# A change to a kernel

A Trainium2 kernel in Tile. Each change is traced through the code before it is run; then its result is given, and at the end why.

## The inputs

From the reference program:

~~~python
D_MODEL = 2048
BATCH = 1
SEQ = 256
DEPTH = 1
CHUNK = 64
EPS = 1e-6
MIX_WIDTH = D_MODEL
SSD_HEAD_DIM = 64
SSD_INNER = MIX_WIDTH // 2
SSD_HEADS = SSD_INNER // SSD_HEAD_DIM
SSD_GROUPS = 2
SSD_STATE = 128
SSD_CONV = 4
SSD_CONV_DIM = SSD_INNER + 2 * SSD_GROUPS * SSD_STATE
FOX_HEAD_DIM = 64
FOX_INNER = MIX_WIDTH - SSD_INNER
FOX_HEADS = FOX_INNER // FOX_HEAD_DIM
Q_BLOCK = 128
PEER_HEADS = 8
PEER_N_KEYS = 128
PEER_N_EXPERTS = PEER_N_KEYS * PEER_N_KEYS
PEER_KEY_DIM = 256
PEER_TOPK = 16
PEER_TOKEN_BLOCK = 128
IN_SPLITS = (SSD_INNER, SSD_CONV_DIM, SSD_HEADS, FOX_INNER, FOX_INNER, FOX_INNER, FOX_HEADS)
IN_PROJ_DIM = sum(IN_SPLITS)
N_MEM = 256
HEAD_DIM = 128
N_ATTN_HEADS = 8
ATTN_WIDTH = N_ATTN_HEADS * HEAD_DIM
CONV_CH = D_MODEL // 2
MIX_WIDTH_2 = ATTN_WIDTH + CONV_CH
IN_WIDTH = 3 * ATTN_WIDTH + 2 * CONV_CH
CONV_K = 31
MOBA_BLOCK = 256
MOBA_TOPK = 3
Q_CHUNK = 64
N_BUCKETS = 32
MAX_DISTANCE = 2048
N_CROSS_HEADS = 4
CROSS_HEAD_DIM = 128
def setup_inputs(seed=0):
    out = dict(first_inputs(seed))
    for name, value in second_inputs(seed + 1).items():
        if name != "x":
            out[name + "_2"] = value
    return out
def setup_inputs(seed=0):
    import zlib
    import numpy as np
    out = dict(_drawn_inputs(seed))
    spreads = {}
    factors = {'g_mix_2': 5.426,
     'conv_b_2': 3.152,
     'conv_ln_g_2': 5.822,
     'conv_ln_b_2': 6.466,
     'g_cross_2': 8.0,
     'g_mem_2': 8.0,
     'g_mlp_2': 9.465,
     'g_final_2': 7.911}
    for name, (base, spread) in spreads.items():
        noise = np.random.default_rng([zlib.crc32(name.encode()), seed]).standard_normal(out[name].shape)
        drawn = base * np.exp(spread * noise) if base else spread * noise
        out[name] = __import__('jax').numpy.asarray(drawn.astype(out[name].dtype))
    for name, factor in factors.items():
        out[name] = (out[name] * factor).astype(out[name].dtype)
    return out
~~~

## The kernel

This version passes the check below. Parts that the changes do not touch are left out, as marked.

~~~python
import math
from collections import deque
from contextlib import ExitStack
import numpy as np
import concourse.bass as bass
from concourse import mybir
F32 = mybir.dt.float32
F32R = mybir.dt.float32r
F16 = mybir.dt.float16
U32 = mybir.dt.uint32
AF = mybir.ActivationFunctionType
OP = mybir.AluOpType
AX = mybir.AxisListType
PSUM = bass.MemoryType.PSUM
DRAM = bass.MemoryType.DRAM
P = 128
T = 256
D = 2048
KD = D // P
EPS = 1e-6
NEG = -1e30
GSCALE = 2.0 ** 15
RATES = (2, 4, 1, 1.2, 1, 2, 2, 2, 3, 6, 6, 6)
VEC = {}
_o = 0
for _n, _w in (
    ("ln1", 16), ("ln2", 16), ("lnf", 16), ("g_mix", 16), ("g_cross", 16), ("g_mem", 16),
    ("g_mlp", 16), ("ssd_norm", 8), ("conv_w", 48), ("conv_b", 12), ("conv_w2", 248),
    ("conv_b2", 8), ("ln_g2", 8), ("ln_b2", 8), ("dtf_b", 32), ("a_log", 16), ("d_skip", 16),
):
    VEC[_n] = (_o, _o + _w)
    _o += _w
NVEC = _o
CON = {}
_o = 0
for _n, _w in (
    ("ident", 128), ("tri", 128), ("ones", 128), ("mask_qk", 256), ("mask_kq", 128),
    ("iota", 128),
):
    CON[_n] = (_o, _o + _w)
    _o += _w
NCON = _o
def build(tc, A, out):
    nc = tc.nc
    mm = nc.tensor.matmul
    es = ExitStack()
    with es:
        const = es.enter_context(tc.tile_pool(name="const", bufs=1))
        main = es.enter_context(tc.tile_pool(name="main", bufs=1))
        wp = es.enter_context(tc.tile_pool(name="wstream", bufs=3))
        ps = es.enter_context(tc.tile_pool(name="psum", bufs=2, space=PSUM))
        dram = es.enter_context(tc.tile_pool(name="dram", bufs=1, space=DRAM))
        lanes = [deque(), deque()]
        turn = [0]
        def later(gen, lane=0):
            lanes[lane].append(gen)
        credit = [0.0]
        def step(n=1):
            if n > 0:
                credit[0] += n
                n = int(credit[0])
                credit[0] -= n
            while n and (lanes[0] or lanes[1]):
                turn[0] ^= 1
                lane = lanes[turn[0]]
                if lane:
                    if next(lane[0], lanes) is lanes:
                        lane.popleft()
                    else:
                        n -= 1
        soon = deque()
        def flush(n=1):
            while n and soon:
                if next(soon[0], soon) is soon:
                    soon.popleft()
                else:
                    n -= 1
        def drain():
            flush(-1)
            step(-1)
        def load_w(src, kt=4, n=512):
            raw = wp.tile([P, 4, 512], F32, name="raw", bufs=3)
            nc.sync.dma_start(raw[:, :kt, :n], src)
            return raw
        def split_w(raw, k0, kt=2, n=512):
            hi = wp.tile([P, 2, 512], F32R, name="whi", bufs=3)
            lo = wp.tile([P, 2, 512], F32R, name="wlo", bufs=3)
            nc.scalar.copy(hi[:, :kt, :n], raw[:, k0 : k0 + kt, :n])
            nc.vector.tensor_sub(
                lo[:, :kt, :n], raw[:, k0 : k0 + kt, :n], hi[:, :kt, :n].bitcast(F32)
            )
            return hi, lo
        def gemm_block(xh, xl, ks, src, evac, rate=2):
            acc = [ps.tile([P, 512], F32, name="acc%d" % t) for t in range(2)]
            n = len(ks)
            for g in range(0, n, 4):
                raw = load_w(src(g // 4))
                for k0 in range(0, 4, 2):
                    hi, lo = split_w(raw, k0)
                    for k in range(2):
                        kk = ks[g + k0 + k]
                        first = g + k0 + k == 0
                        last = g + k0 + k == n - 1
                        for t in range(2):
                            tsl = slice(t * P, t * P + P)
                            mm(acc[t], xh[:, kk, tsl], hi[:, k], start=first, stop=False)
                            mm(acc[t], xh[:, kk, tsl], lo[:, k], start=False, stop=False)
                            mm(acc[t], xl[:, kk, tsl], hi[:, k], start=False, stop=last)
                    flush()
                step(rate)
            after = evac(acc)
            if after is not None:
                next(after)
                soon.append(after)
        def new_hT():
            h = main.tile([P, KD, T], F32R, name="hTh", tag="hTh", bufs=2)
            l = main.tile([P, KD, T], F32R, name="hTl", tag="hTl", bufs=2)
            return h, l
        def scratch(shape, tag):
            return main.tile(shape, F32, name="scr", tag=tag, bufs=2)
        def tp_tile():
            return ps.tile([P, 512], F32, name="tp")
        def mm_tile():
            return ps.tile([P, 512], F32, name="mm")
        def tpose(src, ncols=2):
            tp = tp_tile().rearrange("p (c t) -> p c t", c=2)
            for c in range(ncols):
                for t in range(2):
                    nc.tensor.transpose(tp[:, c, t * P : t * P + P], src(c, t), ident)
            return tp
        def split_x(h, l, c0, tp, n=2, g=None):
            if g is None:
                nc.scalar.copy(h[:, c0 : c0 + n], tp[:, :n])
                nc.vector.tensor_sub(l[:, c0 : c0 + n], tp[:, :n], h[:, c0 : c0 + n].bitcast(F32))
                return
            for c in range(n):
                s = g[:, c0 + c : c0 + c + 1]
                nc.scalar.activation(h[:, c0 + c], tp[:, c], AF.Copy, scale=s)
                nc.vector.scalar_tensor_tensor(
                    l[:, c0 + c], tp[:, c], s, h[:, c0 + c].bitcast(F32), OP.mult, OP.subtract
                )
        def transpose_block(h, l, x, nb, g):
            for c2 in range(0, 4, 2):
                c = nb * 4 + c2
                tp = tpose(lambda j, t: x[:, t, (c + j) * P : (c + j + 1) * P])
                split_x(h, l, c, tp, g=g)
                yield
        def rstd_of(ss, n, name, extra=None):
            tot = main.tile([P, 2], F32, name="rtot", bufs=2)
            nc.vector.tensor_reduce(tot, ss, AX.X, OP.add)
            if extra is not None:
                nc.vector.tensor_mul(tot, tot, extra)
            nc.scalar.activation(tot, tot, AF.Sqrt, bias=epsc, scale=1.0 / n)
            r = main.tile([P, 2], F32, name=name, bufs=1)
            nc.vector.reciprocal(r, tot)
            return r
        def sq_sum(x, acc_col, n=512):
            junk = main.tile([P, 512], F16, name="junk", bufs=1)
            nc.scalar.activation(junk[:, :n], x, AF.Square, accum_out=acc_col)
        con = const.tile([P, NCON], F32)
        vec = const.tile([P, NVEC], F32)
        nc.sync.dma_start(vec, A["vecs"])
        C = {n: con[:, a:b] for n, (a, b) in CON.items()}
        V = {n: vec[:, a:b] for n, (a, b) in VEC.items()}
        ident = C["ident"]
        epsc = const.tile([P, 1], F32)
        nc.vector.memset(epsc, EPS)
        env = dict(locals())
        front(env)
        peer(env)
        second(env)
def phase_pool(tc, name, right=False):
    kw = {"side": "right" if tc.default_side == "left" else "left"} if right else {}
    return tc.tile_pool(name=name, bufs=1, reuse_waits="tile", **kw)
class NS:
    def __init__(self, d):
        self.__dict__.update(d)
def bc(ap, shape):
    return ap.to_broadcast(shape)
def front(env):
    z = NS(env)
    nc, ps, main, wp, A, tc, mm = z.nc, z.ps, z.main, z.wp, z.A, z.tc, z.mm
    V, C, ident = z.V, z.C, z.ident
    es2 = ExitStack()
    fp = es2.enter_context(phase_pool(tc, "fox", True))
    with phase_pool(tc, "ssd", True) as sp:
        xh, xl = z.new_hT()
        xT = z.scratch([P, KD, T], "hTh")
        def load_x(g):
            gs = slice(4 * g, 4 * g + 4)
            nc.sync.dma_start(xT[:, gs], A["xT"][:, gs])
            for k in range(4 * g, 4 * g + 4):
                s = V["ln1"][:, k : k + 1]
                nc.scalar.activation(xh[:, k], xT[:, k], AF.Copy, scale=s)
                nc.vector.scalar_tensor_tensor(
                    xl[:, k], xT[:, k], s, xh[:, k].bitcast(F32), OP.mult, OP.subtract
                )
        def src(nb):
            return lambda g: A["w_in"][nb, g]
        def src0(g):
            load_x(g)
            return A["w_in"][0, g]
        pre0 = []
        def evac0(acc):
            nc.sync.dma_start(z.con, A["cons"])
            for t in range(2):
                xr = z.load_w(A["x"][:, t].rearrange("p (a b) -> p a b", b=512))
                for b in range(4):
                    z.sq_sum(xr[:, b], ss[:, t, b : b + 1])
            pre0.extend(acc)
        ss = main.tile([P, 2, 4], F32, name="ss", bufs=2)
        z.gemm_block(xh, xl, range(16), src0, evac0)
        r = z.rstd_of(ss, D, "rstd1")
        r8 = main.tile([P, 2], F32, name="rstd1q")
        nc.vector.tensor_scalar_mul(r8, r, 0.125)
        mh, ml = z.new_hT()
        wdt = z.load_w(A["w_in_s"], 1)
        cat = fp.tile([P, 2, 32], F32)
        dt = sp.tile([P, 2, 16], F32)
        acc = z.mm_tile()
        for k0 in range(0, 16, 8):
            wh = wp.tile([P, 2, 512], F32R, name="whi", bufs=3)
            wl = wp.tile([P, 2, 512], F32R, name="wlo", bufs=3)
# ... lines 224 to 234 left out
        dT = sp.tile([32, T], F32)
# ... lines 236 to 243 left out
        cum = fp.tile([P, 2, 32], F32)
        cumT = fp.tile([P, 384], F32R)
        sel = fp.tile([P, 32], F32R)
        ea = sp.tile([P, 16], F32)
        def decays():
            cat2 = cat.rearrange("p a b -> p (a b)")
            e = sp.tile([P, 64], F32)
            s = sp.tile([P, 64], F32)
            s2 = sp.tile([P, 64], F32)
            pl = sp.tile([P, 64], F32)
# ... lines 254 to 270 left out
            Ae = sp.tile([P, 16], F32)
# ... lines 272 to 284 left out
            cat0 = sp.tile([P, 32], F32)
# ... lines 286 to 305 left out
        cv = sp.tile([P, 12, T], F32)
# ... lines 307 to 324 left out
        def evac_xbc(nb):
            def f(acc):
                sb = fp.tile([P, 2, 512], F32, name="pre", bufs=2)
                for t in range(2):
                    nc.scalar.activation(sb[:, t], acc[t], AF.Copy, scale=r[:, t : t + 1])
                z.later(conv(nb, sb))
            return f
# ... lines 332 to 335 left out
        sz = sp.tile([P, 2, 1024], F32)
        def evac_z(nb):
            def f(acc):
                for t in range(2):
                    nc.scalar.activation(
                        sz[:, t, nb * 512 : nb * 512 + 512], acc[t], AF.Silu, scale=r[:, t : t + 1]
                    )
            return f
        for nb in range(2):
            z.gemm_block(xh, xl, range(16), src(3 + nb), evac_z(nb))
        def ssd():
            xs = sp.tile([P, 2, 1024], F32)
            xdt = sp.tile([P, 2, 1024], F32)
# ... lines 349 to 361 left out
            Bt = sp.tile([P, 2, P], F32)
# ... lines 363 to 366 left out
            cb = sp.tile([P, 2, 2, P], F32)
# ... lines 368 to 374 left out
            ssg = sp.tile([P, 2, 2], F32)
            yield
            for g in range(2):
                gs = slice(g * 512, g * 512 + 512)
                py = [z.mm_tile() for t in range(2)]
                st = sp.tile([P, 512], F32, name="st", bufs=1)
                for hq in range(2):
                    L = sp.tile([P, 4, 2, P], F32, name="L", bufs=2)
# ... lines 383 to 399 left out
                    xd = sp.tile([P, 4, 64], F32, name="xd", bufs=2)
# ... lines 401 to 423 left out
                for t in range(2):
# ... lines 425 to 431 left out
                    if t:
                        yo = sp.tile([P, 8, 64], F32, name="yo")
# ... lines 434 to 442 left out
            rg = sp.tile([P, 2, 2], F32)
# ... lines 444 to 454 left out
        def tposed(o, sb):
            for c2 in range(0, 4, 2):
                tp = z.tpose(lambda j, t: sb[:, t, (c2 + j) * P : (c2 + j + 1) * P])
                nc.scalar.copy(o[:, c2 : c2 + 2], tp)
                yield
        env["tposed"] = tposed
        def qkv(half, pool):
            sb = {}
            def evac(n):
                def f(acc):
                    if n == "v":
                        sb[n] = pool.tile([P, 2, 512], F32, name="v_f")
                    else:
                        sb[n] = fp.tile([P, 2, 512], F32, name="pre", bufs=2)
# ... lines 469 to 473 left out
                    if n != "v":
                        sb[n] = pool.tile([P, 4, T], F32, name=n + "T")
# ... lines 476 to 480 left out
        def heads(half, qT, kT, v):
            def first(i):
# ... lines 483 to 490 left out
                yield softmax_causal(
                    z, fp, sc,
                    lambda t: (cum[:, t, 16 + h : 17 + h], OP.add, C["mask_qk"][:, P * (1 - t) :]),
                )
            def second(i, s):
                pr, j = divmod(i, 2)
                hp = slice(j * 64, j * 64 + 64)
                pt = transposed(z, fp, s)
                yield
                po = attend(z, pt, v, slice(pr * P, pr * P + P))
                c = 8 + half * 4 + pr
                nc.scalar.copy(mh[hp, c], po[hp, :T])
                nc.vector.tensor_sub(ml[hp, c], po[hp, :T], mh[hp, c].bitcast(F32))
                yield
            return two_by_two(8, first, second)
        args = qkv(0, fp)
        z.drain()
    xp = z.es.enter_context(tc.tile_pool(name="xp", bufs=1))
    x = xp.tile([P, 2, D], F32, name="x")
# ... lines 510 to 516 left out
    def res(nb, ss=None, to=None, g=None):
        sl = slice(nb * 512, nb * 512 + 512)
        def f(acc):
            for t in range(2):
                nc.vector.tensor_add(x[:, t, sl], acc[t], x[:, t, sl])
                if ss is not None:
                    z.sq_sum(x[:, t, sl], ss[:, t, nb : nb + 1])
            yield
            if to is not None:
                yield from z.transpose_block(*to, x, nb, g)
        return f
# ... lines 528 to 531 left out
    ss2 = main.tile([P, 2, 4], F32, name="ss", bufs=2)
# ... lines 533 to 538 left out
def two_by_two(n, first, second):
    prev = None
    for i in range(n + 1):
        s = None
        if i < n:
            for s in first(i):
                yield
        if i:
            yield from second(i - 1, prev)
        prev = s
def softmax_causal(z, pool, sc, bias):
    nc = z.nc
    s = pool.tile([P, 384], F32, name="s_att", bufs=3)
    mx = pool.tile([P, 2], F32, name="mx_att", bufs=2)
    sm = pool.tile([P, 2], F32, name="sm_att", bufs=2)
# ... lines 554 to 564 left out
def transposed(z, pool, s):
    tp = z.tp_tile()
    for j in range(3):
        z.nc.tensor.transpose(tp[:, j * P : j * P + P], s[:, j * P : j * P + P], z.ident)
    pt = pool.tile([P, 384], F32, name="pt_att", bufs=2)
    z.nc.scalar.copy(pt, tp[:, :384])
    return pt
def attend(z, pt, v, vs):
    po = z.mm_tile()
    z.mm(po[:, :T], v[:, 0, vs], pt[:, :T], start=True, stop=False)
    z.mm(po[:, P:T], v[:, 1, vs], pt[:, T:384], start=False, stop=True)
    return po
def peer(env):
# ... lines 578 to 581 left out
    TB = 8
    NC = 32
    es2 = ExitStack()
    rp = es2.enter_context(phase_pool(tc, "route", True))
    with phase_pool(tc, "peer") as pp:
        gsel = pp.tile([P, 2, P], F32)
        i12 = pp.tile([P, 2, 2, P], F32)
        iok = pp.tile([P, 16, 16], F16)
# ... lines 590 to 611 left out
        def top16(src, vals, idx):
            n = src.shape[-1]
            tmp = scr[:, 3, 0:T]
            nc.vector.max(vals[:, 0:8], src)
            nc.vector.max_index(idx[:, 0:8], vals[:, 0:8], src)
            nc.vector.match_replace(tmp[:, :n], vals[:, 0:8], src, -3e38)
            nc.vector.max(vals[:, 8:16], tmp[:, :n])
            nc.vector.max_index(idx[:, 8:16], vals[:, 8:16], tmp[:, :n])
        def route(h, t):
            v = rp.tile([P, 2, 16], F32, name="v_p", bufs=2)
            iu = rp.tile([P, 2, 16], U32, name="iu_p", bufs=2)
# ... lines 623 to 625 left out
            fi = rp.tile([P, 2, 16, 16], F16, name="if_p", bufs=1)
# ... lines 627 to 633 left out
            sc = rp.tile([P, 16], F32, name="sc_p", bufs=2)
            pu = rp.tile([P, 16], U32, name="pu_p", bufs=2)
# ... lines 636 to 638 left out
            ab = rp.tile([P, 2, 16], U32, name="ab_p", bufs=2)
            nc.vector.tensor_scalar(ab[:, 0], pu, 4, None, OP.logical_shift_right)
            nc.vector.tensor_scalar(ab[:, 1], pu, 15, None, OP.bitwise_and)
            abf = rp.tile([P, 2, 16], F16, name="abf_p", bufs=2)
            nc.scalar.copy(abf, ab)
            eq = rp.tile([P, 2, 16, 16], F16, name="eq_p", bufs=1)
# ... lines 645 to 653 left out
            mx = rp.tile([P, 1], F32, name="mx_p", bufs=2)
            sm = rp.tile([P, 1], F32, name="sm_p", bufs=2)
# ... lines 656 to 659 left out
        i1T = pp.tile([P, T], F16)
        i2T = pp.tile([P, T], F16)
        gh = pp.tile([P, T], F16)
        gl = pp.tile([P, T], F16)
        iota = pp.tile([P, P, TB], F16)
# ... lines 665 to 681 left out
        def gates(q, Ga, Gb, t0):
            tsl = slice(t0, t0 + TB)
            sh = [P, NC, TB]
            B = pp.tile([P, P, TB], F16, name="ohB", bufs=2)
            nc.vector.tensor_tensor(B, iota, i2T[:, tsl].unsqueeze(1).to_broadcast([P, P, TB]), OP.is_equal)
            Ao = pp.tile([P, NC, TB], F16, name="ohA", bufs=2)
            Ag = pp.tile([P, 2, NC, TB], F16, name="ohAg", bufs=2)
# ... lines 689 to 700 left out
                if q == 0:
                    nc.vector.tensor_mul(Ga[:, :, tsl], pg[:, :16], Ga[:, :, tsl])
                else:
                    nc.scalar.copy(Ga[:, :, tsl], pg[:, :16])
                nc.scalar.copy(Gb[:, :, tsl], pg[:, 16:])
                return
            pg = z.mm_tile().rearrange("p (t i) -> p t i", i=2 * NC)
            for t in range(TB):
                mm(pg[:, t], B[:, :, t], Ag[:, :, t], start=True, stop=True)
            pg = pg.rearrange("p t (a i) -> p a i t", a=2)
            for G, i0 in ((Ga, 0), (Gb, 16)):
                Gv = G[:, :, tsl]
                nc.scalar.copy(Gv, pg[:, 0, i0 : i0 + 16])
                nc.vector.tensor_add(Gv, pg[:, 1, i0 : i0 + 16], Gv)
        def up(e, evac, rate=1):
            for nb in range(4):
                def f(acc, nb=nb):
                    ge = [pp.tile([P, 512], F32, name="ge_p", bufs=3) for t in range(2)]
                    for t in range(2):
                        nc.scalar.activation(ge[t], acc[t], AF.Gelu, scale=r2[:, t : t + 1])
                    yield
                    if evac is None:
                        for t in range(2):
                            nc.sync.dma_start(a2d[:, t, nb * 512 : nb * 512 + 512], ge[t])
                        return
                    for c2 in range(0, 4, 2):
                        tp = z.tpose(lambda j, t: ge[t][:, (c2 + j) * P : (c2 + j + 1) * P])
                        evac(nb * 4 + c2, tp)
                        yield
                z.gemm_block(th, tl, range(16), lambda g: A["peer_u"][e * 4 + nb, g], f, rate)
        def add(nb):
            def f(acc):
                for t in range(2):
                    xx = x[:, t, nb * 512 : nb * 512 + 512]
                    nc.vector.scalar_tensor_tensor(xx, acc[t], 1.0 / GSCALE, xx, OP.mult, OP.add)
            return f
        def down(e, wh, wl, fin=None, rate=1):
            for nb in range(4):
                z.gemm_block(wh, wl, range(16), lambda g: A["peer_v"][e, nb, g], (fin or add)(nb), rate)
        slots = [pp.tile([P, 16, T], F32, name="G%d" % i) for i in range(3)]
        def all_gates(q):
            for t0 in range(0, T, TB):
                gates(q, slots[2 * q % 3], slots[(2 * q + 1) % 3], t0)
                yield
        def routing(nb):
            for h in range(2 * nb, 2 * nb + 2):
                for t in range(2):
                    yield from route(h, t)
            if nb == 3:
                selected()
                yield
        for nb in range(4):
            z.gemm_block(th, tl, range(16), lambda g: A["wq"][nb, g], scores(nb), RATES[0])
        a2d = z.dram.tile([P, 2, D], F32)
        for e in range(2):
            def evac0(c, tp, e=e):
                nc.scalar.copy(slots[2 * e][:, c : c + 2], tp)
            up(e, evac0, RATES[1 + e])
            if e == 0:
                z.later(all_gates(0))
        up(2, None, RATES[3])
        z.drain()
        es2.close()
        def split(src):
            wh, wl = z.new_hT()
            for c in range(0, 16, 2):
                nc.scalar.copy(wh[:, c : c + 2], src[:, c : c + 2])
                nc.vector.tensor_sub(wl[:, c : c + 2], src[:, c : c + 2], wh[:, c : c + 2].bitcast(F32))
            return wh, wl
        def product():
            for c in range(0, 16, 4):
                src = slots[1][:, c : c + 4]
                nc.vector.tensor_mul(src, src, slots[2][:, c : c + 4])
                yield
        def product2(a2):
            for c in range(0, 16, 2):
                tp = z.tpose(lambda j, t: a2[:, t, (c + j) * P : (c + j + 1) * P])
                nc.vector.tensor_mul(slots[2][:, c : c + 2], tp, slots[2][:, c : c + 2])
                yield
        wh, wl = split(slots[0])
        z.later(product())
        z.later(all_gates(1))
        down(0, wh, wl, rate=RATES[4])
        wh, wl = split(slots[1])
        a2 = pp.tile([P, 2, D], F32, name="a2", tag="G1")
        nc.sync.dma_start(a2, a2d)
        z.later(product2(a2))
        down(1, wh, wl, rate=RATES[5])
        z.drain()
        wh, wl = split(slots[2])
        slots[1] = pp.tile([P, 16, T], F32, name="G1", tag="G1")
        z.later(all_gates(2))
        down(2, wh, wl)
        def memory_norm():
            ssm = main.tile([P, 2, 4], F32, name="ssm", bufs=1)
            for t in range(2):
                mn = z.load_w(A["mem"][:, t].rearrange("p (a b) -> p a b", b=512))
                for b in range(4):
                    z.sq_sum(mn[:, b], ssm[:, t, b : b + 1])
                    yield
            env["rm"] = z.rstd_of(ssm, D, "rstdm")
        for e in range(3, 8):
            if e % 2 == 0:
                z.drain()
            wh, wl = z.new_hT()
            def evac1(c, tp, e=e, wh=wh, wl=wl):
                g = slots[e % 3][:, c : c + 2]
                nc.vector.tensor_mul(g, tp, g)
                nc.scalar.copy(wh[:, c : c + 2], g)
                nc.vector.tensor_sub(wl[:, c : c + 2], g, wh[:, c : c + 2].bitcast(F32))
            up(e, evac1)
            if e == 4:
                z.later(all_gates(3))
            if e == 6:
                z.later(memory_norm())
            if e < 7:
                down(e, wh, wl)
        z.drain()
        lnf = pp.tile([P, D], F32, name="lnf", tag="G0")
        nc.sync.dma_start(lnf, A["lnf"].partition_broadcast(P))
        sa = main.tile([P, 2, 4], F32, name="ss", bufs=2)
        sb = main.tile([P, 2, 4], F32, name="ssb", bufs=1)
        nh, nl = z.new_hT()
        def fin(nb):
            def f(acc):
                sl = slice(nb * 512, nb * 512 + 512)
                for t in range(2):
                    xx = x[:, t, sl]
                    nc.vector.scalar_tensor_tensor(xx, acc[t], 1.0 / GSCALE, xx, OP.mult, OP.add)
                    z.sq_sum(xx, sa[:, t, nb : nb + 1])
                    nc.vector.tensor_mul(xx, xx, lnf[:, sl])
                    z.sq_sum(xx, sb[:, t, nb : nb + 1])
                yield
                yield from z.transpose_block(nh, nl, x, nb, V["g_mix"])
            return f
        down(7, wh, wl, fin)
        r0 = z.rstd_of(sa, D, "rstd3")
        r0s = main.tile([P, 2], F32, name="rstd3s")
        nc.vector.tensor_mul(r0s, r0, r0)
        r1 = z.rstd_of(sb, D, "rstd4", extra=r0s)
        nc.vector.tensor_mul(r1, r1, r0)
        def scaled():
            for t in range(2):
                nc.vector.tensor_scalar_mul(x[:, t], x[:, t], r0[:, t : t + 1])
                yield
        z.soon.append(scaled())
        env["nh"], env["nl"] = nh, nl
        env["rn"] = r1
def second(env):
    z = NS(env)
    nc, ps, main, wp, A, tc, mm = z.nc, z.ps, z.main, z.wp, z.A, z.tc, z.mm
    V, C, ident, x = z.V, z.C, z.ident, z.x
    res = env["res"]
    nh, nl, r = z.nh, z.nl, z.rn
    tposed = env["tposed"]
    with phase_pool(tc, "mix2") as fp:
        mh, ml = z.new_hT()
        def src(nb):
            return lambda g: A["w_in2"][nb, g]
        ap = ExitStack()
        att = ap.enter_context(phase_pool(tc, "att2", True))
        rb = fp.tile([33, 8], F32)
        nc.vector.memset(rb[32:33], NEG)
        nc.sync.dma_start(rb[0:32], A["rel_bias"])
        scr = fp.tile([P, 2, 512], F32, name="scr", tag="uv", bufs=2)
        bk, bv = scr[:33, 0, :384], scr[:8, 1, :384]
        nc.sync.dma_start(bk, A["bucket"])
        bias = att.tile([P, 8, T], F32)
        bd = z.dram.tile([8, P, 384], F32)
        pb = z.mm_tile()
        mm(pb[:8, :384], rb, bk, start=True, stop=True)
        nc.scalar.copy(bv, pb[:8, :384])
        nc.sync.dma_start(bd, bv.unsqueeze(1).to_broadcast([8, P, 384]))
        for h in range(8):
            nc.sync.dma_start(bias[:, h], toeplitz(bd[h]))
        hc = fp.tile([P, 8, T + 30], F32, name="hc")
        nc.vector.memset(hc[:, :, :30], 0.0)
        cc = fp.tile([P, 8, T], F32, name="cc")
        def conv(half):
            for c in range(half * 4, half * 4 + 4):
                w = V["conv_w2"][:, c * 31 : c * 31 + 31]
                o = cc[:, c]
                nc.vector.tensor_scalar(o, hc[:, c, 0:T], w[:, 0:1], V["conv_b2"][:, c : c + 1], OP.mult, OP.add)
                for tap in range(1, 31):
                    nc.vector.scalar_tensor_tensor(
                        o, hc[:, c, tap : tap + T], w[:, tap : tap + 1], o, OP.mult, OP.add
                    )
                    if tap % 3 == 0:
                        yield
        def norm_conv():
            pm = z.mm_tile()
            for c in range(8):
                mm(pm[:, :T], C["ones"], cc[:, c], start=c == 0, stop=c == 7)
            mu = fp.tile([P, T], F32, name="mu")
            nc.vector.tensor_scalar_mul(mu, pm[:, :T], 1.0 / 1024)
            yield
            pv = z.mm_tile()
            for c in range(0, 8, 2):
                for j in range(2):
                    nc.vector.tensor_sub(cc[:, c + j], cc[:, c + j], mu)
                sq = fp.tile([P, 2, T], F32, name="sq", tag="ug", bufs=1)
                nc.scalar.activation(sq, cc[:, c : c + 2], AF.Square)
                for j in range(2):
                    mm(pv[:, :T], C["ones"], sq[:, j], start=c + j == 0, stop=c + j == 7)
            rv = fp.tile([P, T], F32, name="rv")
            nc.scalar.activation(rv, pv[:, :T], AF.Sqrt, bias=z.epsc, scale=1.0 / 1024)
            nc.vector.reciprocal(rv, rv)
            yield
            for c in range(8):
                nc.vector.tensor_mul(cc[:, c], cc[:, c], rv)
                nc.scalar.activation(
                    cc[:, c], cc[:, c], AF.Silu, bias=V["ln_b2"][:, c : c + 1], scale=V["ln_g2"][:, c : c + 1]
                )
                nc.scalar.copy(mh[:, 8 + c], cc[:, c])
                nc.vector.tensor_sub(ml[:, 8 + c], cc[:, c], mh[:, 8 + c].bitcast(F32))
                if c % 2:
                    yield
        for half in range(2):
            uv = fp.tile([P, 2, 512], F32, name="uv", bufs=2)
            ug = fp.tile([P, 2, 512], F32, name="ug", bufs=1)
            def ev(acc, uv=uv):
                for t in range(2):
                    nc.scalar.activation(uv[:, t], acc[t], AF.Copy, scale=r[:, t : t + 1])
            def eg(acc, half=half, uv=uv, ug=ug):
                for t in range(2):
                    nc.scalar.activation(ug[:, t], acc[t], AF.Sigmoid, scale=r[:, t : t + 1])
                    nc.vector.tensor_mul(uv[:, t], uv[:, t], ug[:, t])
                yield
                yield from tposed(hc[:, half * 4 : half * 4 + 4, 30:], uv)
                z.later(conv(half))
                if half:
                    z.later(norm_conv())
            z.gemm_block(nh, nl, range(16), src(half * 2), ev, RATES[6])
            z.gemm_block(nh, nl, range(16), src(half * 2 + 1), eg, RATES[6])
        def qkv(half):
            sb = {}
            def evac(n):
                def f(acc):
                    if n == "v":
                        pre = sb[n] = att.tile([P, 2, 512], F32, name="v_m", bufs=2)
                    else:
                        pre = fp.tile([P, 2, 512], F32, name="uv", bufs=2)
                    for t in range(2):
                        nc.scalar.activation(pre[:, t], acc[t], AF.Copy, scale=r[:, t : t + 1])
                    yield
                    if n != "v":
                        sb[n] = att.tile([P, 4, T], F32, name=n + "T", bufs=2)
                        yield from tposed(sb[n], pre)
                return f
            for i, n in enumerate("qkv"):
                z.gemm_block(nh, nl, range(16), src(4 + 3 * half + i), evac(n), RATES[7 + half])
            return half, sb["q"], sb["k"], sb["v"]
        sc8 = 128 ** -0.5
        def heads(half, qT, kT, v):
            def first(j):
                h = half * 4 + j
                sc = z.mm_tile()
                for t in range(2):
                    o, n = t * P, (t + 1) * P
                    mm(sc[:, o : o + n], qT[:, j, t * P : t * P + P], kT[:, j, :n], start=True, stop=True)
                yield
                yield softmax_causal(z, att, sc, lambda t: (sc8, OP.mult, bias[:, h, P * (1 - t) :]))
            def second(j, s):
                h = half * 4 + j
                pt = transposed(z, att, s)
                yield
                po = attend(z, pt, v, slice(j * P, j * P + P))
                nc.scalar.copy(mh[:, h], po[:, :T])
                nc.vector.tensor_sub(ml[:, h], po[:, :T], mh[:, h].bitcast(F32))
                yield
            return two_by_two(4, first, second)
        args = qkv(0)
        z.later(heads(*args), 1)
        args = qkv(1)
        z.later(heads(*args), 1)
        while len(z.lanes[1]) > 1:
            z.step()
        for nb in range(4):
            z.gemm_block(mh, ml, range(4), lambda g: A["w_out2"][nb, 0], res(nb), RATES[9])
        meh, mel = z.new_hT()
        def load_mem(g):
            mT = fp.tile([P, 4, T], F32, name="mT", tag="uv", bufs=2)
            nc.sync.dma_start(mT, A["memT"][:, 4 * g : 4 * g + 4])
            for c in range(4):
                k = 4 * g + c
                s = V["g_mem"][:, k : k + 1]
                nc.scalar.activation(meh[:, k], mT[:, c], AF.Copy, scale=s)
                nc.vector.scalar_tensor_tensor(
                    mel[:, k], mT[:, c], s, meh[:, k].bitcast(F32), OP.mult, OP.subtract
                )
            return A["w_c"][1, g]
        ctile = {}
        def ev(n, rs):
            def f(acc):
                sb = fp.tile([P, 2, 512], F32, name="c_" + n, tag="uv", bufs=2)
                for t in range(2):
                    nc.scalar.activation(sb[:, t], acc[t], AF.Copy, scale=rs[:, t : t + 1])
                yield
                if n == "v":
                    ctile[n] = sb
                    return
                o = fp.tile([P, 4, T], F32, name="c_T" + n, tag={"q": "uv", "k": "ug"}[n], bufs={"q": 2, "k": 1}[n])
                ctile[n] = o
                yield from tposed(o, sb)
            return f
        z.gemm_block(meh, mel, range(16), load_mem, ev("k", z.rm), RATES[10])
        while z.lanes[1]:
            z.step()
        ap.close()
        cp = ap.enter_context(phase_pool(tc, "cross", True))
        for nb in range(4):
            z.gemm_block(mh, ml, range(4, 8), lambda g: A["w_out2"][nb, 1], res(nb), RATES[11])
        z.drain()
        ss = main.tile([P, 2, 4], F32, name="ss", bufs=2)
        qh = cp.tile([P, KD, T], F32R, name="c_h")
        ql = cp.tile([P, KD, T], F32R, name="c_l")
        for nb in range(4):
            z.gemm_block(
                mh, ml, range(8, 16), lambda g: A["w_out2"][nb, 2 + g], res(nb, ss, (qh, ql), V["g_cross"])
            )
        r5 = z.rstd_of(ss, D, "rstd5")
        z.gemm_block(qh, ql, range(16), lambda g: A["w_c"][0, g], ev("q", r5))
        ohl = fp.tile([P, 2, 4, T], F32R, name="c_o", tag="cc")
        oh, ol = ohl[:, 0], ohl[:, 1]
        pts = fp.tile([P, 4, 2 * T], F32, name="c_p", tag="hc")
        def weights(h):
            qT, kT = ctile["q"], ctile["k"]
            sc = z.mm_tile()
            for t in range(2):
                mm(sc[:, t * T : t * T + T], qT[:, h, t * P : t * P + P], kT[:, h], start=True, stop=True)
            yield
            mx = cp.tile([P, 2], F32, name="mx_c", bufs=2)
            sm = cp.tile([P, 2], F32, name="sm_c", bufs=2)
            s = cp.tile([P, 2, T], F32, name="s_c", bufs=2)
            nc.vector.tensor_reduce(mx, sc.rearrange("p (t m) -> p t m", t=2), AX.X, OP.max)
            nc.vector.tensor_scalar_mul(mx, mx, -sc8)
            for t in range(2):
                nc.scalar.activation(
                    s[:, t], sc[:, t * T : t * T + T], AF.Exp, bias=mx[:, t : t + 1], scale=sc8,
                    accum_out=sm[:, t : t + 1],
                )
            nc.vector.reciprocal(sm, sm)
            for t in range(2):
                nc.vector.tensor_scalar_mul(s[:, t], s[:, t], sm[:, t : t + 1])
            yield
            tp = z.tp_tile()
            for t in range(2):
                for m in range(2):
                    o = m * T + t * P
                    nc.tensor.transpose(tp[:, o : o + P], s[:, t, m * P : m * P + P], ident)
            nc.scalar.copy(pts[:, h], tp)
            yield
        z.flush(-1)
        for h in range(4):
            z.later(weights(h), h % 2)
        z.gemm_block(meh, mel, range(16), lambda g: A["w_c"][2, g], ev("v", z.rm), 3)
        z.drain()
        v = ctile["v"]
        for h in range(4):
            po = z.mm_tile()
            for m in range(2):
                mm(
                    po[:, :T], v[:, m, h * P : h * P + P], pts[:, h, m * T : m * T + T],
                    start=m == 0, stop=m == 1,
                )
            nc.scalar.copy(oh[:, h], po[:, :T])
            nc.vector.tensor_sub(ol[:, h], po[:, :T], oh[:, h].bitcast(F32))
        ss = main.tile([P, 2, 4], F32, name="ss", bufs=2)
        fh, fl = z.new_hT()
        for nb in range(4):
            z.gemm_block(oh, ol, range(4), lambda g: A["wo_c"][nb, g], res(nb, ss, (fh, fl), V["g_mlp"]))
        r = z.rstd_of(ss, D, "rstd6")
        z.flush(-1)
        ap.close()
    with phase_pool(tc, "mlp") as fp:
        gf = fp.tile([P, D], F32)
        nc.sync.dma_start(gf, A["g_final"].partition_broadcast(P))
        ss = main.tile([P, 2, 4], F32, name="ss", bufs=2)
        for q in range(4):
            hh, hl = z.new_hT()
            for nb in range(4):
                def f(acc, nb=nb, hh=hh, hl=hl):
                    sb = fp.tile([P, 2, 512], F32, name="hid", bufs=2)
                    for t in range(2):
                        nc.scalar.activation(sb[:, t], acc[t], AF.Relu, scale=r[:, t : t + 1])
                    nc.scalar.activation(sb, sb, AF.Square)
                    yield
                    for c2 in range(0, 4, 2):
                        tp = z.tpose(lambda j, t: sb[:, t, (c2 + j) * P : (c2 + j + 1) * P])
                        z.split_x(hh, hl, nb * 4 + c2, tp)
                        yield
                z.gemm_block(fh, fl, range(16), lambda g: A["w1"][q * 4 + nb, g], f)
            for nb in range(4):
                z.gemm_block(hh, hl, range(16), lambda g: A["w2"][nb, q * 4 + g], res(nb, ss if q == 3 else None))
        r = z.rstd_of(ss, D, "rstd7")
        for nb in range(4):
            sl = slice(nb * 512, nb * 512 + 512)
            for t in range(2):
                nc.vector.scalar_tensor_tensor(x[:, t, sl], x[:, t, sl], r[:, t : t + 1], gf[:, sl], OP.mult, OP.mult)
                nc.sync.dma_start(z.out[0, t * P : t * P + P, sl], x[:, t, sl])
def toeplitz(rows):
    return bass.AP(rows.tensor, rows.offset + 127, [[383, P], [1, T]])
def tiles(w):
    K, N = w.shape
    return np.ascontiguousarray(w.reshape(K // 512, 4, P, N // 512, 512).transpose(3, 0, 2, 1, 4))
def feat(v):
    v = np.asarray(v)
    n = v.shape[0] // P
    return v.reshape((n, P) + v.shape[1:]).transpose((1, 0) + tuple(range(2, v.ndim + 1))).reshape(P, -1)
# ... lines 1110 to 1127 left out
def layout(I):
    A = {}
# ... lines 1130 to 1183 left out
def kernel(**inputs):
# ... lines 1185 to 1189 left out
    for name, a in layout({n: np.asarray(a) for n, a in inputs.items()}).items():
        a = np.ascontiguousarray(a)
        arrays[f"in_{name}_dram"] = a
        A[name] = nc.dram_tensor(f"in_{name}_dram", a.shape, mybir.dt.from_np(a.dtype), kind="ExternalInput").ap()
    out = nc.dram_tensor("out_0_dram", (1, T, D), F32, kind="ExternalOutput").ap()
# ... lines 1195 to 1199 left out
~~~

## The check

Each version is built for the chip and then run in the instruction-level simulator with its race detector on. The run must end, and the outputs must be finite and agree with the reference within bounds. A version can fail by a data race, a semaphore race, a deadlock, NaN or inf, wrong values, a read of memory that it has not written, or a refusal by the build. The simulator fills memory that was never written with NaN and refuses most reads of bytes that still belong to an earlier tile. Tile gives a tile its slot at its first write; tiles of one tag take their slots in the order in which the code first writes them, while other ready work may be reordered; a deadlock over slots is found when the kernel is built. The race detector takes semaphore waits and drains, with what follows from them, as order. Queue order serves between TensorE's matmuls and transposes, except in the row-tile case below; on another engine it does not order a compute instruction's write after an earlier compute instruction's read, whatever the distance. It also counts as data races, when nothing orders them, two engines on one PSUM bank and 32-partition quadrant, reads included; two matmuls from different row tiles of one tiling mode into one bank and quadrant; and two Pool instructions in which different Q7 cores both read or both write the same 16 partitions, the cores being counted from each operand's start partition. A wait on an engine's compute instruction covers its earlier compute instructions. Most reads of SBUF or PSUM bytes last written under another tensor's name are refused, padding included.

## Change 1, to the kernel above

~~~diff
--- before.py
+++ after.py
@@ -20,7 +20,7 @@
 EPS = 1e-6
 NEG = -1e30
 GSCALE = 2.0 ** 15
-RATES = (2, 4, 1, 1.2, 1, 2, 2, 2, 3, 6, 6, 6)
+RATES = (2, 4, 1, 1.2, 1, 2, 2, 2, 3, 4, 4, 4)
 VEC = {}
 _o = 0
 for _n, _w in (
~~~

### Trace

1. The single hunk changes `RATES[9]`, `RATES[10]` and `RATES[11]` from 6 to 4. They pace `z.step` in three places of `second`: the four `w_out2[nb, 0]` blocks, the `load_mem` block, and the four `w_out2[nb, 1]` blocks. No shape, index or engine operand changes. The change moves where lane generators are emitted: `conv`, `norm_conv` (tags `mu`, `ug`, PSUM `mm`) and `heads` (pool `att`).

2. Yield counts. `conv(half)` yields at taps 3, 6, ..., 30, which is 10 per channel over 4 channels, so 40. `norm_conv` yields 1 after `mu`, 1 after `rv`, and 4 in the last loop, so 6. Lane 0 therefore holds 40 + 40 + 6 = 86. The `sq` tiles are created on the call that ends in yield 82. `heads` through `two_by_two(4, ...)` gives 2 yields from `first` and 2 from `second` per head, so 16.

3. Lane 0 up to `qkv(1)`. The `eg` generator of half 0 needs two flushes for `tposed`; the third, in group 1 of the next block, calls `z.later(conv(half))`. That block then has 3 groups of `step(2)`: 6. The half-1 `eg` block adds 8 (14). `qkv(0)` has three blocks at rate 2: 24 more (38). `conv(1)` and `norm_conv` are queued meanwhile. The fraction left by rate 1.2 stays under 1 and adds no step to integer rates.

4. `qkv(1)`: 12 groups at rate 3 give 36 steps, shared with `heads(0)` in lane 1. Lane 1 takes its 16, lane 0 takes 20 (58). The exhausted generator is popped on its seventeenth visit, so `while len(z.lanes[1]) > 1` finds only `heads(1)`.

5. Does the `range(4)` gemm read unwritten `mh[:, 0..3]`? No: `heads(0)` has run fully. Do the `range(4, 8)` blocks read `mh[:, 4..7]` early? `while z.lanes[1]: z.step()` precedes them and `ap.close()`. Channels 8 to 15 are read only after `z.drain()`. These readers close.

6. Tag `ug`, `bufs=1`, has another user: `ev("k", z.rm)` makes `c_Tk` with `tag={"q": "uv", "k": "ug"}[n]`, while `norm_conv` makes `sq` with `tag="ug", bufs=1`. Which comes first in the code order?

7. At rate 6: the four `w_out2[nb, 0]` blocks give 24 steps, 12 per lane (lane 0 at 70, `heads(1)` at 12). `load_mem` has 4 groups, 24 steps, against 16 + 4 = 20 remaining. Lane 0 reaches 86 before the `k` evacuation, so every `sq` precedes `c_Tk`.

8. At rate 4: the first four blocks give 16 steps, 8 per lane (66 and 8). `load_mem` gives 16 more, 8 per lane (74 and 16). The `while z.lanes[1]` loop mainly pops `heads(1)` and gives lane 0 about one or two yields (about 75). `norm_conv` has not started.

9. The next gemm is `w_out2[0, 1]`. Its two flushes resume the `k` generator, which is behind at most finished `res` generators. `o = fp.tile(...)` with tag `ug` is first written by `tposed`. Its `step(4)` brings lane 0 to about 79; the next block's brings it to about 83, passing 82. Even if the exact count is off by one or two, `sq` is emitted after `c_Tk`.

10. Can `sq` get the slot? It must wait until `c_Tk` is released, which depends on all accessors of `c_Tk`. Those include `kT[:, h]` in `weights(h)`, queued after `ev("q", r5)`. `qT` comes from the gemm on `qh`, `ql`, which `res(nb, ss, (qh, ql), ...)` makes after the gemm over `mh[:, 8:16]`. Those channels come from `nc.scalar.copy(mh[:, 8 + c], cc[:, c])` in `norm_conv`, after `rv`, after `pv`, whose matmuls read `sq`. The cycle is `sq` → release of `c_Tk` → `weights` → `qh` → `mh[:, 8:]` → `rv` → `sq`. No reordering of ready work breaks it, since all its edges are data or slot edges.

11. Remaining places: tag `cc` is taken by `c_o` and `hc` by `c_p` after `z.drain()`, so their order is unchanged. Tag `uv` has no user in `conv` or `norm_conv`. The bodies of `softmax_causal` are partly left out, but its call adds no yield to the count, as `yield softmax_causal(...)` is one.

12. Forecast: slot wait of `sq` on `c_Tk` in the single-buffer tag `ug` forms a cycle on every schedule and should be reported when the kernel is built. No data race or stale read is met before it.

Verdict before the run: it deadlocks (chance of passing: 4 in 100).

### Result

The version deadlocked.

~~~text
DeadlockException: Deadlock detected!
Tile sq_19543 (needed by I-19544, InstActivation from kernel.py::902) is waiting for a slot of tag 'ug' of pool 'mix2' (bufs=1); all of that tag's slots are held by c_Tk_19447.
Tile whi_19735 (needed by I-19737, InstTensorCopy from kernel.py::88) is waiting for a slot of tag 'whi' (without tag= or offset=, a tile's tag is its name) of pool 'wstream' (bufs=3); all of that tag's slots are held by whi_19685, whi_19701, whi_19719.
Tile raw_19853 (needed by I-19854, InstDMACopy from kernel.py::83) is waiting for a slot of tag 'raw' (without tag= or offset=, a tile's tag is its name) of pool 'wstream' (bufs=3); all of that tag's slots are held by raw_19717, raw_19759, raw_19811.
If the tiles on a line above must be live at the same time, raise bufs= for their tag or give some of them another tag.
  line 1195, in kernel: with _tile.TileContext(nc) as tc:
~~~

## Trying a fix

Step 10 found it: `sq_19543`, needed by I-19544, waits for the one `ug` slot held by `c_Tk_19447`; the `whi` and `raw` lines, three slots each, are stalled weights behind it. `sq` needs a slot already retired: `hc`, whose readers all precede `mu`.

~~~diff
--- before.py
+++ after.py
@@ -899,5 +899,5 @@
                 for j in range(2):
                     nc.vector.tensor_sub(cc[:, c + j], cc[:, c + j], mu)
-                sq = fp.tile([P, 2, T], F32, name="sq", tag="ug", bufs=1)
+                sq = fp.tile([P, 2, T], F32, name="sq", tag="hc", bufs=1)
                 nc.scalar.activation(sq, cc[:, c : c + 2], AF.Square)
                 for j in range(2):
~~~

Lane 0 runs both `conv` generators before `norm_conv`, so `hc` can be released before `sq`; `c_p` follows only after `z.drain()`. The 2048 bytes of `sq` fit inside the 9152 of `hc`, so the tag does not grow. `c_Tk` then waits only for the old `ug` tiles. PSUM tag `mm` has no holder waiting on `norm_conv`. The remaining risk is an unseen fault behind the deadlock in this later emission, which looks small. Chance of passing: 93 in 100.

The patched version passed the check.

The run confirms that the order over tag `ug` was the whole fault for this check; the patched version was not run on a chip. The patch cures the fault. It adds no order beyond the data's own: `sq` needs `mu`, which follows every `conv`, and `c_p` already came after `norm_conv`. The patch keeps the change's three rates. No run tested where `RATES[9]` to `RATES[11]` could stop between 6 and 4.

## Why change 1 failed

The deciding rule stands in the message: a tile waits while all slots of its tag are held. A wait for a slot becomes a deadlock when each holder has an access that depends on the waiting tile. Before the change, only the pacing kept `sq` and `c_Tk` in a safe order over tag `ug`; no line of `norm_conv` or of the `k` evacuation enforced it.

On a chip. The build stops while the instructions are being ordered, so no program exists and nothing reaches a chip.

The trace in hindsight. Recounting bears out the deciding steps 6, 8, 9 and 10. The "about one or two yields" of step 8 is exactly one or two, depending on `turn`, and either leaves `sq` after `c_Tk`, which settles the doubt in step 9. Step 11 touched the partly left-out `softmax_causal`, but its call site counts as one yield. The lines on `whi` and `raw` were not forecast; they vanished in the patched version, so they named no separate cause.

To carry over. When a change alters the pacing of interleaved generators, recount the yields to see whether tiles sharing a tag are still first written in an order in which no tile waits for slots whose holders all have accesses that depend on it.
